# A change to a kernel

A Trainium2 kernel in Tile. Each change is traced through the code before it is run; then its result is given, and at the end why.

## The inputs

From the reference program:

~~~python
D_MODEL = 1024
BATCH = 1
SEQ = 256
DEPTH = 4
N_MIXERS = 3
N_LAYERS_A = (DEPTH + 2) // 3
N_LAYERS_B = (DEPTH + 1) // 3
N_LAYERS_C = DEPTH // 3
HEAD_DIM = 64
ROT_DIM = HEAD_DIM // 4
ROPE_THETA = 500000.0
NORM_EPS = 1e-6
NEG_INF = -1e30
Q_BLOCK = 128
DIFF_HEADS = D_MODEL // (2 * HEAD_DIM)
DIFF_QK_WIDTH = DIFF_HEADS * 2 * HEAD_DIM
DIFF_V_DIM = 2 * HEAD_DIM
DIFF_SUBLN_EPS = 1e-5
MOBA_HEADS = D_MODEL // HEAD_DIM
MOBA_BLOCK = 256
MOBA_TOPK = 3
NSA_HEADS = D_MODEL // HEAD_DIM
NSA_GROUPS = NSA_HEADS // 4
NSA_REP = NSA_HEADS // NSA_GROUPS
NSA_Q_BLOCK = 64
CMP_LEN = 32
CMP_STRIDE = 16
CMP_HIDDEN = 4 * HEAD_DIM
SLC_BLOCK = 64
SLC_TOPK = 16
WINDOW = 512
FORCED_SCORE = 1e9
NSA_KV_WIDTH = NSA_GROUPS * HEAD_DIM
NSA_IN_WIDTH = NSA_HEADS * HEAD_DIM + 6 * NSA_KV_WIDTH + 3 * NSA_HEADS
D_FF = 2816
kernel_name = "hybrid_diff_moba_nsa_macaron_trunk"
_drawn_inputs = setup_inputs
def setup_inputs(seed: int = 0) -> dict:
    key = jax.random.key(seed)
    ks = jax.random.split(key, 15)
    def nrm(k, shape):
        return jax.random.normal(k, shape, jnp.float32)
    def w(k, shape, fan_in):
        return nrm(k, shape) * fan_in ** -0.5
    return {
        "x": nrm(ks[0], (BATCH, SEQ, D_MODEL)),
        "norm_g": 1.0 + 0.05 * nrm(ks[1], (DEPTH, 6, D_MODEL)),
        "ffn_w_in": w(ks[2], (DEPTH, 2, D_MODEL, 2 * D_FF), D_MODEL),
        "ffn_w_out": w(ks[3], (DEPTH, 2, D_FF, D_MODEL), D_FF),
        "diff_w_in": w(ks[4], (N_LAYERS_A, D_MODEL, 3 * DIFF_QK_WIDTH), D_MODEL),
        "diff_w_out": w(ks[5], (N_LAYERS_A, DIFF_HEADS * DIFF_V_DIM, D_MODEL), DIFF_HEADS * DIFF_V_DIM),
        "diff_lambda": 0.1 * nrm(ks[6], (N_LAYERS_A, 4, HEAD_DIM)),
        "diff_subln": 1.0 + 0.05 * nrm(ks[7], (N_LAYERS_A, DIFF_V_DIM)),
        "moba_w_in": w(ks[8], (N_LAYERS_B, D_MODEL, 3 * MOBA_HEADS * HEAD_DIM), D_MODEL),
        "moba_w_out": w(ks[9], (N_LAYERS_B, MOBA_HEADS * HEAD_DIM, D_MODEL), MOBA_HEADS * HEAD_DIM),
        "nsa_w_in": w(ks[10], (N_LAYERS_C, D_MODEL, NSA_IN_WIDTH), D_MODEL),
        "nsa_w_out": w(ks[11], (N_LAYERS_C, NSA_HEADS * HEAD_DIM, D_MODEL), NSA_HEADS * HEAD_DIM),
        "nsa_cmp_pe": 0.2 * nrm(ks[12], (N_LAYERS_C, 2, CMP_LEN, HEAD_DIM)),
        "nsa_cmp_w1": w(ks[13], (N_LAYERS_C, 2, CMP_LEN * HEAD_DIM, CMP_HIDDEN), CMP_LEN * HEAD_DIM),
        "nsa_cmp_w2": w(ks[14], (N_LAYERS_C, 2, CMP_HIDDEN, HEAD_DIM), CMP_HIDDEN),
    }
def setup_inputs(seed=0):
    import zlib
    import numpy as np
    out = dict(_drawn_inputs(seed))
    spreads = {}
    factors = {}
    for name, (base, spread) in spreads.items():
        noise = np.random.default_rng([zlib.crc32(name.encode()), seed]).standard_normal(out[name].shape)
        drawn = base * np.exp(spread * noise) if base else spread * noise
        out[name] = jnp.asarray(drawn.astype(out[name].dtype))
    for name, factor in factors.items():
        out[name] = (out[name] * factor).astype(out[name].dtype)
    return out
~~~

## The kernel

This version passes the check below. Parts that the changes do not touch are left out, as marked.

~~~python
import math
from contextlib import ExitStack
import numpy as np
import concourse.bass as bass
import concourse.tile as tile
from concourse import mybir
F32 = mybir.dt.float32
F32R = mybir.dt.float32r
AF = mybir.ActivationFunctionType
ALU = mybir.AluOpType
AX = mybir.AxisListType
PSUM = bass.MemoryType.PSUM
P = 128
S = 256
NT = S // P
D = 1024
KD = D // P
DEPTH = 4
DH = 64
NPAIR = D // P
D_FF = 2816
ROT = 16
# ... lines 23 to 25 left out
SCALE = DH ** -0.5
NSA_IN = 2608
CMP_LEN = 32
CMP_STRIDE = 16
NC_CMP = S // CMP_STRIDE - 1
CMP_HID = 256
NGRP = 4
IN_NAMES = ["x", "norm_g", "ffn_w_in", "ffn_w_out", "diff_w_in", "diff_w_out", "diff_lambda",
            "diff_subln", "moba_w_in", "moba_w_out", "nsa_w_in", "nsa_w_out", "nsa_cmp_pe",
            "nsa_cmp_w1", "nsa_cmp_w2", "rope"]
class Trunk:
    def __init__(self, tc, ctx, a):
        self.tc, self.nc, self.a = tc, tc.nc, a
        pool = lambda name, bufs, **k: ctx.enter_context(tc.tile_pool(name=name, bufs=bufs, **k))
        self.const = pool("const", 1)
        self.raw = pool("raw", 3)
        self.wt = pool("wt", 4)
        self.xp = pool("xp", 2)
        self.work = pool("work", 1)
        self.small = pool("small", 4)
        self.mm = pool("mm", 2, space=PSUM)
# ... lines 47 to 52 stand in the diff
        self.h = []
        for t in range(NT):
            h = c.tile([P, D], F32, name=f"h{t}")
            nc.sync.dma_start(h, self.a["x"][0, t * P:(t + 1) * P, :])
            self.h.append(h)
        self.ident = c.tile([P, P], F32, name="ident")
# ... lines 59 to 63 left out
    def attn_consts(self):
# ... lines 65 to 69 left out
        self.cmask = c.tile([P, NT, CMP_STRIDE], F32, name="cmask")
        nc.gpsimd.memset(self.cmask, 0.0)
        for t in range(NT):
            nc.gpsimd.affine_select(out=self.cmask[:, t], in_=self.cmask[:, t], compare_op=ALU.is_ge, fill=NEG,
                                    base=t * P - CMP_LEN + 1, pattern=[[-CMP_STRIDE, CMP_STRIDE]],
# ... lines 75 to 79 left out
        self.rope_t = c.tile([P, NT, 2 * ROT], F32, name="rope_t")
# ... lines 81 to 84 left out
    def power(self, v, n=1):
        r = self.stat(n)
        src = self.negh if n == 1 else self.negh.to_broadcast([P, n])
        self.nc.gpsimd.tensor_tensor(r, v, src, op=ALU.pow)
        return r
    def unit(self, W, r0, nk, c0, w, home=None):
        nc = self.nc
        self.n += 1
        raw = self.raw.tile([P, nk, w], F32, tag="raw", name=f"raw{self.n}")
        nc.sync.dma_start(raw, W[r0:r0 + nk * P, c0:c0 + w].rearrange("(k p) n -> p k n", p=P))
        return self.split_unit(raw, nk, w, home or self.wt)
    def split_unit(self, raw, nk, w, home):
        nc = self.nc
        hi = home.tile([P, nk, w], F32R, tag="hi", name=f"hi{self.n}")
        lo = home.tile([P, nk, w], F32R, tag="lo", name=f"lo{self.n}")
        nc.scalar.copy(hi, raw)
        nc.vector.tensor_tensor(lo, raw, hi.bitcast(F32), op=ALU.subtract)
        return hi, lo, nk, w
    def product(self, out, x, units, first=True, last=True, cols=None):
        nc = self.nc
        steps = []
        for kt, (hi, lo, nk, w) in units:
            s = slice(0, w) if cols is None else cols
            for k in range(nk):
                steps += [(x[0][:, kt + k, :], hi[:, k, s]), (x[0][:, kt + k, :], lo[:, k, s]),
                          (x[1][:, kt + k, :], hi[:, k, s])]
        for i, (l, r) in enumerate(steps):
            nc.tensor.matmul(out, l, r, start=first and i == 0, stop=last and i == len(steps) - 1)
    def hilo(self, src, hi, lo):
        self.nc.scalar.copy(hi, src)
        self.nc.vector.tensor_tensor(lo, src, hi.bitcast(F32), op=ALU.subtract)
    def bcast_row(self, row, tag):
        self.n += 1
        g = self.work.tile([P, row.shape[-1]], F32, tag=tag, name=f"{tag}{self.n}")
        self.nc.sync.dma_start(g, row[None, :].to_broadcast([P, row.shape[-1]]))
        return g
    def xprep(self, t, gpre):
# ... lines 122 to 124 left out
        xh = self.xp.tile([P, KD, P], F32R, tag="xh", name=f"xh{self.n}")
        xl = self.xp.tile([P, KD, P], F32R, tag="xl", name=f"xl{self.n}")
# ... lines 127 to 164 left out
        for _ in self.out_steps(y, x, units, first, last):
            pass
    def out_steps(self, y, x, units, first, last):
        nc = self.nc
        steps = [(kt + k, u, k) for kt, u in units for k in range(u[2])]
        for i, (kt, (hi, lo, _, _), k) in enumerate(steps):
# ... lines 171 to 182 left out
    def ffn(self, l, f, X, end):
        nc = self.nc
        with self.tc.tile_pool(name=f"ffn{l}{f}", bufs=2, reuse_waits="tile") as pool, \
                self.tc.tile_pool(name=f"wo{l}{f}", bufs=3, reuse_waits="tile") as wo:
            w_in, w_out = self.a["ffn_w_in"][l, f], self.a["ffn_w_out"][l, f]
            chunks = [(c, min(512, D_FF - c)) for c in range(0, D_FF, 512)]
# ... lines 189 to 194 left out
            def gate_up(j):
                c0, w = chunks[j]
                ug = in_units(c0, w)
                uu = in_units(D_FF + c0, w)
                order = [(0, 0), (1, 0), (0, 1), (1, 1)] if j == 0 else [(0, 0), (0, 1), (1, 0), (1, 1)]
                sl = {}
                for which, t in order:
                    ps = self.mm.tile([P, 512], F32, tag="mm", name=f"ps{l}{f}_{j}_{which}{t}")
                    self.product(ps[:, :w], X[t][0], uu if which else ug)
                    if which == 0:
                        sl[t] = pool.tile([P, 512], F32, tag="sl", name=f"sl{l}{f}_{j}_{t}")
                        nc.scalar.activation(sl[t][:, :w], ps[:, :w], AF.Silu, scale=X[t][1])
                    else:
                        g = pool.tile([P, 512], F32, tag="g", name=f"g{l}{f}_{j}_{t}")
                        nc.vector.scalar_tensor_tensor(g[:, :w], ps[:, :w], X[t][1], sl[t][:, :w],
                                                       op0=ALU.mult, op1=ALU.mult)
                        G[j, t] = g
            def turn(j, t):
                n = chunks[j][1] // P
                g = G.pop((j, t))
                tp = self.tp.tile([P, 4, P], F32, tag="tp", name=f"tpg{l}{f}_{j}_{t}")
                for k in range(n):
                    nc.tensor.transpose(tp[:, k, :], g[:, k * P:(k + 1) * P], self.ident)
                gh = pool.tile([P, 4, P], F32R, tag="gh", name=f"gh{l}{f}_{j}_{t}", bufs=4)
                gl = pool.tile([P, 4, P], F32R, tag="gl", name=f"gl{l}{f}_{j}_{t}", bufs=4)
                self.hilo(tp[:, :n], gh[:, :n], gl[:, :n])
                G[j, t] = (gh, gl)
            def out_units(j):
                c0, w = chunks[j]
                return [(k, self.unit(w_out, c0 + k * P, 2, 0, D, wo)) for k in range(0, w // P, 2)]
            def out(j, t, units):
                if y[t] is None:
                    y[t] = self.ybanks(t)
                self.out_product(t, y[t], G.pop((j, t)), units, j == 0, j == len(chunks) - 1)
            last = len(chunks) - 1
            for j in range(len(chunks)):
                gate_up(j)
                turn(j, 0)
# ... lines 233 to 235 left out
                turn(j, 1)
                if j == last:
                    u2 = out_units(j)
                    out(j, 0, u2)
                    end(0, y[0])
                if j:
                    out(j - 1, 1, u)
                if j == last:
                    out(j, 1, u2)
                    end(1, y[1])
    def attention(self, l, X, end):
        kind, j = l % 3, l // 3
        with self.tc.tile_pool(name=f"attn{l}", bufs=2, reuse_waits="tile") as pool:
# ... lines 249 to 252 left out
            self.oT = []
            for t in range(NT):
                oh = pool.tile([P, KD, P], F32R, name=f"oh{l}_{t}", bufs=1)
                ol = pool.tile([P, KD, P], F32R, name=f"ol{l}_{t}", bufs=1)
                self.oT.append((oh, ol))
            w_out = self.a[("diff_w_out", "moba_w_out", "nsa_w_out")[kind]][j]
            units = {}
            y = [None, None]
            def load(k):
                units[k] = (k, self.unit(w_out, k * P, 2, 0, D))
            def out(t, ks, first, last):
                if y[t] is None:
                    pool, tag = ((self.mm, "mm"), (self.yy, "yy"))[t]
                    self.n += 1
                    y[t] = [pool.tile([P, 512], F32, tag=tag, name=f"y{self.n}_{t}_{b}") for b in range(2)]
                return self.out_steps(y[t], self.oT[t], [units[k] for k in ks], first, last)
            def early():
# ... lines 270 to 277 stand in the diff
            for _ in main:
                pass
            load(4)
            load(6)
            if kind == 0:
                self.drain(out(1, (0, 2), True, False))
                self.subln()
            self.drain(out(0, (4, 6), False, True))
# ... lines 286 to 328 stand in the diff
        x = self.pool.tile([P, heads, dup, DH], F32, tag="nat", name=f"nat{self.n}")
        src = ps.rearrange("p (h d) -> p h d", d=DH)
        for i in range(dup):
            self.nc.scalar.activation(x[:, :, i, :], src, AF.Copy, scale=r)
        return x
    def rope(self, x, t):
        g = self.nc.gpsimd
        n, half = x.shape[1], ROT // 2
        self.n += 1
        s = self.pool.tile([P, n, ROT], F32, tag="rot", name=f"rot{self.n}")
        tab = lambda a, b: self.rope_t[:, t, None, a:b].to_broadcast([P, n, b - a])
        g.tensor_tensor(s[:, :, :half], x[:, :, half:ROT], tab(ROT, ROT + half), op=ALU.mult)
        g.tensor_tensor(s[:, :, half:], x[:, :, :half], tab(ROT + half, 2 * ROT), op=ALU.mult)
        g.tensor_tensor(x[:, :, :ROT], x[:, :, :ROT], tab(0, ROT), op=ALU.mult)
        g.tensor_tensor(x[:, :, :ROT], x[:, :, :ROT], s, op=ALU.add)
# ... lines 344 to 347 left out
            self.nc.tensor.transpose(tp[:, k, :], x[:, k * P:(k + 1) * P], self.ident)
        return tp
    def take_q(self, c, X):
        def take(t, ps):
            x = self.natural(ps, X[t][1], 8)
            self.rope(x[:, :, 0, :], t)
# ... lines 354 to 359 stand in the diff
        tp = self.flip(x)
        s = slice(t * P, (t + 1) * P)
        self.nc.vector.tensor_copy(self.kT[:DH, i0:i0 + 4, 0, s], tp[:DH])
        self.nc.scalar.copy(self.kT[DH:, i0:i0 + 4, 1, s], tp[DH:])
    def take_k(self, c, X):
# ... lines 365 to 371 stand in the diff
        nk = P * (t + 1)
        self.n += 1
        ps = self.yy.tile([P, 2, nk], F32, tag="yy", name=f"sc{self.n}")
        nc.tensor.matmul(ps, self.qT[:, i, t * P:(t + 1) * P], self.kT[:, kt, :, :nk], start=True, stop=True)
        e = self.pool.tile([P, 2, nk], F32, tag=f"e{t}", name=f"e{self.n}", bufs=3)
        top, tot = self.stat(2), self.stat(2)
        for c in range(2):
            nc.vector.tensor_tensor_reduce(e[:, c, :], ps[:, c, :], self.mask[:, S - nk:], -SCALE, 3e38,
                                           op0=ALU.add, op1=ALU.min, accum_out=top[:, c:c + 1])
        for c in range(2):
            nc.scalar.activation(e[:, c, :], e[:, c, :], AF.Exp, scale=-1.0, bias=top[:, c:c + 1],
                                 accum_out=tot[:, c:c + 1])
        r = self.stat(2)
        nc.vector.reciprocal(r, tot)
        return e, r
    def turned(self, a0, a1):
# ... lines 388 to 390 left out
        for b, x in enumerate((a0, a1[:, :P], a1[:, P:])):
# ... lines 392 to 395 left out
    def pipeline(self, jobs, lag=2):
        held = {}
        for s in range(len(jobs) + lag):
            if s >= lag:
                held[s - lag] = jobs[s - lag][1](held[s - lag])
            yield
            if s < len(jobs):
                held[s] = jobs[s][0]()
            yield
# ... lines 405 to 413 stand in the diff
                if coef is not None:
                    nc.vector.tensor_tensor(r, r, coef[t], op=ALU.mult)
                nc.gpsimd.tensor_tensor(p, p, r[:, :, None].to_broadcast(list(p.shape)), op=ALU.mult)
                e.append(p)
            return e
# ... lines 419 to 424 stand in the diff
            o = self.o
            if more:
                more(o)
            for c in range(2):
                nc.tensor.matmul(o, v(0, c), aT[c][:, :2, :], start=first and c == 0, stop=False,
                                 skip_group_check=True)
                nc.tensor.matmul(o[:, P:], v(1, c), aT[c][:, 2, :], start=False, stop=last and c == 1,
                                 skip_group_check=True)
            if last:
# ... lines 434 to 439 stand in the diff
        W = self.a["moba_w_in"][j]
        vz = self.pool.tile([P, NT, NPAIR, 3, DH], F32, name=f"vz{l}", bufs=1)
        nc.gpsimd.memset(vz, 0.0)
        def take_v(c):
# ... lines 444 to 462 stand in the diff
        init = 0.8 - 0.6 * math.exp(-0.3 * l)
        v = pool.tile([P, NT, D], F32, name=f"v{l}", bufs=1)
        lam = pool.tile([P, 2, 2, DH], F32, name=f"lam{l}", bufs=1)
        nc.sync.dma_start(lam, self.a["diff_lambda"][j].rearrange("(a b) d -> a b d", a=2)[None]
                          .to_broadcast([P, 2, 2, DH]))
        prod = pool.tile([P, 2, DH], F32, name=f"prod{l}", bufs=1)
        nc.vector.tensor_tensor(prod, lam[:, :, 0, :], lam[:, :, 1, :], op=ALU.mult)
        ex = self.stat(2)
        nc.vector.tensor_reduce(ex, prod, op=ALU.add, axis=AX.X)
        nc.scalar.activation(ex, ex, AF.Exp)
        nlam = pool.tile([P, 1], F32, name=f"nlam{l}", bufs=1)
        nc.vector.tensor_scalar(nlam, ex[:, 1:2], ex[:, 0:1], -init, op0=ALU.subtract, op1=ALU.add)
        gsub = pool.tile([P, 1], F32, name=f"gsub{l}", bufs=1)
        nc.sync.dma_start(gsub, self.a["diff_subln"][j][:, None])
        gs = pool.tile([P, 1], F32, name=f"gs{l}", bufs=1)
        nc.vector.tensor_scalar(gs, gsub, 1.0 - init, None, op0=ALU.mult)
        ready = []
# ... lines 480 to 485 stand in the diff
                i, on = ready.pop(0)
                tp = self.flip(on.rearrange("p t h d -> p (t h d)"))
                for t in range(NT):
                    oh, ol = self.oT[t]
                    src = tp[:, 2 * t:2 * t + 2, :]
# ... lines 491 to 499 stand in the diff
                    nr = self.stat()
                    nc.vector.tensor_scalar(nr, r[:, 1:2], nlam, None, op0=ALU.mult)
                    nc.gpsimd.tensor_tensor(e[:, 1, :], e[:, 1, :], nr.to_broadcast([P, e.shape[2]]), op=ALU.mult)
                    nc.vector.scalar_tensor_tensor(e[:, 0, :], e[:, 0, :], r[:, 0:1], e[:, 1, :],
                                                   op0=ALU.mult, op1=ALU.add)
                    a.append(e[:, 0, :])
                return a
            def turn(a):
                if i % 2:
# ... lines 509 to 514 stand in the diff
                    self.o = self.yy.tile([P, NT, 2, P], F32, tag="yy", name=f"o{self.n}")
                o, vs = self.o, slice(i * P, (i + 1) * P)
                nc.tensor.matmul(o[:, 0, s, :], aT[:, 0, :], v[:, 0, vs], start=True, stop=True)
                nc.tensor.matmul(o[:, 1, s, :], aT[:, 1, :], v[:, 0, vs], start=True, stop=False)
                nc.tensor.matmul(o[:, 1, s, :], aT[:, 2, :], v[:, 1, vs], start=False, stop=True)
                if s == 0:
                    return
# ... lines 522 to 527 left out
                nc.vector.tensor_scalar(ms, ssq, 1.0 / P, SUBLN_EPS, op0=ALU.mult, op1=ALU.add)
                r = self.power(ms, 4)
                on = pool.tile([P, NT, 2, P], F32, tag="on", name=f"on{self.n}")
                nc.vector.tensor_tensor(on.rearrange("p t h d -> p (t h) d"), o4,
                                        r[:, :, None].to_broadcast([P, 4, P]), op=ALU.mult)
                ready.append((i - 1, on))
            return begin, turn, end
        return self.three(W, X, take_v, [job(i) for i in range(NPAIR)], early)
    def nsa(self, l, j, X, early):
        nc, pool, a = self.nc, self.pool, self.a
        W = a["nsa_w_in"][j]
        kc0, ks0, kw0 = D, D + 512, D + 1024
        nb = CMP_STRIDE
        vz = pool.tile([P, NT, 2, 2 * NGRP + 1, DH], F32, name=f"vz{l}", bufs=1)
        nc.gpsimd.memset(vz, 0.0)
        gates = pool.tile([P, NT, 3, 2 * NPAIR], F32, name=f"gates{l}", bufs=1)
        kc, vc = [self.work.tile([P, NGRP, S], F32, tag=tag, name=f"{tag}c{l}") for tag in ("xg", "yg")]
        for x in (kc, vc):
            nc.gpsimd.memset(x[DH:, :, S - nb:], 0.0)
        def blocks(dst, x, t):
            tp = self.flip(x.rearrange("p h u d -> p (h u d)"))
            n = P - nb
            nc.vector.tensor_copy(dst[:DH, :, t * P:(t + 1) * P], tp[:DH])
            if t == 0:
                nc.scalar.copy(dst[DH:, :, :n], tp[DH:, :, nb:])
            else:
                nc.scalar.copy(dst[DH:, :, n:n + P], tp[DH:])
        def turning(ps, t):
            x = self.natural(ps, X[t][1], NGRP, 2)
# ... lines 557 to 559 left out
        def values(branch, t, ps):
            src = ps.rearrange("p (g d) -> p g d", d=DH)
            nc.scalar.activation(vz[:, t, branch, 1::2, :], src, AF.Copy, scale=X[t][1])
        def take_c(t, ps):
            k = turning(ps[:, :256], t)
            v = self.natural(ps[:, 256:], X[t][1], NGRP, 2)
            def later():
                blocks(kc, k, t)
                blocks(vc, v, t)
            return later
        def take_k(branch, t, ps):
            x = turning(ps, t)
            return lambda: self.put_k(x.rearrange("p h u d -> p (h u d)"), branch * NGRP, t)
        def take_s(t, ps):
            values(0, t, ps[:, 256:])
            return take_k(0, t, ps[:, :256])
        def take_w(t, ps):
            values(1, t, ps[:, :256])
            nr = self.stat()
            nc.vector.tensor_scalar(nr, X[t][1], -1.0, None, op0=ALU.mult)
            gt = gates[:, t].rearrange("p c h -> p h c")
            nc.scalar.activation(gt, ps[:, 256:].rearrange("p (h c) -> p h c", c=3), AF.Exp, scale=nr)
            gt = gates[:, t]
            nc.vector.tensor_scalar(gt, gt, 1.0, None, op0=ALU.add)
# ... lines 584 to 597 stand in the diff
            es = []
            for t in range(NT):
                self.n += 1
                ps = self.yy.tile([P, 4, 2, DH], F32, tag="yy", name=f"pc{self.n}")
                for k in range(4):
                    i = 2 * g0 + k
                    nc.tensor.matmul(ps[:, k], self.qT[:, i, t * P:(t + 1) * P], kcb[:, i // 2],
                                     start=True, stop=True)
                e = pool.tile([P, 8, 2 * nb], F32, tag="ec", name=f"ec{self.n}")
                nc.gpsimd.memset(e, 0.0)
                s = e[:, :, :nb]
                nc.vector.tensor_tensor(s, ps[:, :, :, :nb].rearrange("p a b n -> p (a b) n"),
                                        self.cmask[:, t, None, :].to_broadcast([P, 8, nb]), op=ALU.add)
                top, tot, r = self.stat(8), self.stat(8), self.stat(8)
                nc.vector.tensor_reduce(top, s, op=ALU.max, axis=AX.X)
                nc.vector.tensor_tensor(s, s, top[:, :, None].to_broadcast([P, 8, nb]), op=ALU.subtract)
                nc.scalar.activation(s, s, AF.Exp, scale=SCALE)
                nc.vector.tensor_reduce(tot, s, op=ALU.add, axis=AX.X)
                nc.vector.reciprocal(r, tot)
                nc.vector.tensor_tensor(r, r, gates[:, t, 0, 4 * g0:4 * g0 + 8], op=ALU.mult)
                nc.vector.tensor_tensor(s, s, r[:, :, None].to_broadcast([P, 8, nb]), op=ALU.mult)
                es.append(e)
            return es
        def comp_turn(es):
            pT = self.work.tile([P, 2, S], F32, tag="junk", name=f"pT{self.n}")
            for t, e in enumerate(es):
# ... lines 624 to 628 left out
            return pT
        def job(i, b):
            g = i // 2
            def v(kt, c):
                return vz[:, kt, b, 2 * g + 1 - c:2 * g + 3 - c, :].rearrange("p u d -> p (u d)")
            def more(o):
# ... lines 635 to 644 stand in the diff
                if at == (0, 1):
                    comp[half] = comp_turn(comp[half])
# ... lines 647 to 653 stand in the diff
    def cmp_blocks(self, l, j, kc, vc):
        nc, a = self.nc, self.a
        nb = CMP_STRIDE
        self.n += 1
        raw = self.raw.tile([P, 2048], F32, tag="raw", name=f"room{self.n}")
        room = {
            "pe": raw[:nb, :256].rearrange("p (c u d) -> p c u d", c=2, u=2),
            "w2": raw[:, 256:768].rearrange("p (c k u d) -> p c k u d", c=2, k=2, u=2),
            "hid": raw[:, 768:1024],
            "e": raw[:, 1024:1280],
            "hk": raw[:, 1280:1408].rearrange("p (k x) -> p k x", k=2),
            "peT": raw[:, 1408:1440].rearrange("p (c l) -> p c l", c=2),
        }
        pe, peT = room["pe"], room["peT"]
        nc.sync.dma_start(pe, a["nsa_cmp_pe"][j].rearrange("c (u l) d -> l c u d", u=2))
        for u in range(2):
            nc.sync.dma_start(room["w2"][:, :, :, u, :], a["nsa_cmp_w2"][j].rearrange("c (k p) d -> p c k d", p=P))
        tp = self.tp.tile([P, 4, P], F32, tag="tp", name=f"tppe{l}")
# ... lines 672 to 706 stand in the diff
        tp = self.tp.tile([P, 4, P], F32, tag="tp", name=f"tph{l}")
        hv = self.work.tile([P, 2, NGRP, 4, 2 * nb], F32, tag="xg", name=f"hv{l}")
        nc.gpsimd.memset(hv, 0.0)
        for k in range(2):
            nc.tensor.transpose(tp[:, k, :], hid[:, k * P:(k + 1) * P], self.ident)
        nc.scalar.copy(hk, tp[:, :2, :DH])
        for k in range(2):
            for r in range(4):
                nc.vector.tensor_copy(hv[:, k, :, r, :nb], tp[:, k, DH:].rearrange("p (g n) -> p g n", n=nb))
        room["hv"] = hv
    def cmp_out(self, l, room):
        nc, nb = self.nc, CMP_STRIDE
        w2, hk, hv = room["w2"], room["hk"], room["hv"]
        kcb = self.pool.tile([P, NGRP, 2, DH], F32, name=f"kcb{l}", bufs=1)
        vcb = self.work.tile([P, NGRP, 2, P], F32, tag="yg", name=f"vcb{l}")
        nc.gpsimd.memset(kcb, 0.0)
        nc.gpsimd.memset(vcb, 0.0)
        ps = self.yy.tile([P, NGRP, nb], F32, tag="yy", name=f"pk{l}")
        for k in range(2):
            nc.tensor.matmul(ps, w2[:, 0, k].rearrange("p u d -> p (u d)"), hk[:, k, :], start=k == 0, stop=k == 1)
        nc.vector.tensor_copy(kcb[:DH, :, 0, :nb], ps[:DH])
        nc.vector.tensor_copy(kcb[DH:, :, 1, :nb], ps[DH:])
        ps = self.yy.tile([P, NGRP, P], F32, tag="yy", name=f"pv{l}")
        for g in range(NGRP):
# ... lines 731 to 733 left out
        for r in range(4):
            p, d = slice(32 * r, 32 * r + 32), slice(r % 2 * DH, r % 2 * DH + DH)
            nc.vector.tensor_copy(vcb[p, :, r // 2, d], ps[p, :, d])
        return kcb, vcb
    def run(self, phases):
        a = self.a
        state = {}
        def prep(i, t):
            l, kind, f = phases[i]
            k = {("ffn", 0): 0, ("attn", 0): 2, ("ffn", 1): 4}[kind, f]
            if t == 0:
                state["gpre"] = self.bcast_row(a["norm_g"][l, k], "gpre")
            state.setdefault("X", [None, None])[t] = self.xprep(t, state["gpre"])
        for t in range(NT):
            prep(0, t)
        for i, (l, kind, f) in enumerate(phases):
            X = list(state["X"])
            k = {("ffn", 0): 1, ("attn", 0): 3, ("ffn", 1): 5}[kind, f]
            gpost = self.bcast_row(a["norm_g"][l, k], "gpost")
            def end(t, y):
                self.finish(t, y, gpost, kind == "ffn")
                if i + 1 < len(phases):
                    prep(i + 1, t)
                else:
                    self.nc.sync.dma_start(a["out"][0, t * P:(t + 1) * P, :], self.h[t])
            if kind == "ffn":
                self.ffn(l, f, X, end)
            else:
                self.attention(l, X, end)
PHASES = [(l, k, f) for l in range(DEPTH) for k, f in (("ffn", 0), ("attn", 0), ("ffn", 1))]
def rope_table():
    half = ROT // 2
    inv = np.float32(500000.0) ** (-np.arange(half, dtype=np.float32) / np.float32(half))
# ... lines 767 to 769 left out
def program(tc, args, phases=PHASES):
    with ExitStack() as ctx:
        tr = Trunk(tc, ctx, args)
        if any(k == "attn" for _, k, _ in phases):
# ... lines 774 to 789 left out
~~~

## The check

Each version is built for the chip and then run in the instruction-level simulator with its race detector on. The run must end, and the outputs must be finite and agree with the reference within bounds. A version can fail by a data race, a semaphore race, a deadlock, NaN or inf, wrong values, a read of memory that it has not written, or a refusal by the build. The simulator fills memory that was never written with NaN and refuses most reads of bytes that still belong to an earlier tile. Tile gives a tile its slot at its first write; tiles of one tag take their slots in the order in which the code first writes them, while other ready work may be reordered; a deadlock over slots is found when the kernel is built. The race detector takes semaphore waits and drains, with what follows from them, as order. Queue order serves between TensorE's matmuls and transposes, except in the row-tile case below; on another engine it does not order a compute instruction's write after an earlier compute instruction's read, whatever the distance. It also counts as data races, when nothing orders them, two engines on one PSUM bank and 32-partition quadrant, reads included; two matmuls from different row tiles of one tiling mode into one bank and quadrant; and two Pool instructions in which different Q7 cores both read or both write the same 16 partitions, the cores being counted from each operand's start partition. A wait on an engine's compute instruction covers its earlier compute instructions. Most reads of SBUF or PSUM bytes last written under another tensor's name are refused, padding included.

## Change 1, to the kernel above

~~~diff
--- before.py
+++ after.py
@@ -47,6 +47,7 @@
         self.tp = pool("tp", 2, space=PSUM)
         self.yy = pool("yy", 4, space=PSUM)
         self.n = 0
+        self.later, self.done = None, set()
         self.consts()
     def consts(self):
         nc, c = self.nc, self.const
@@ -270,8 +271,13 @@
                 load(0)
                 load(2)
                 yield
-                yield from out(0, (0, 2), True, False)
+                for i, _ in enumerate(out(0, (0, 2), True, False)):
+                    while i < 3 and ("o", i + 1) not in self.done:
+                        yield
+                    yield
+            self.done = set()
             main, side, quota = getattr(self, ("diff", "moba", "nsa")[kind])(l, j, X, early)
+            self.main = main
             for s, _ in enumerate(side):
                 for _ in range(quota(s)):
                     next(main, None)
@@ -286,43 +292,34 @@
             end(0, y[0])
             self.drain(out(1, (4, 6) if kind == 0 else (0, 2, 4, 6), kind != 0, True))
             end(1, y[1])
+    def until(self, *marks):
+        while not self.done.issuperset(marks):
+            next(self.main)
     def drain(self, g):
         for _ in g:
             pass
-    def products(self, W, X, chunks, pair_first=False):
-        units = {}
-        def load(c):
-            if c < len(chunks) and c not in units:
-                c0, w, nk, _ = chunks[c]
-                units[c] = [(k, self.unit(W, k * P, nk, c0, w)) for k in range(0, KD, nk)]
-        order = [(c, t) for c in range(len(chunks)) for t in range(NT)]
-        if pair_first:
-            order[1], order[2] = order[2], order[1]
-        load(0)
-        wait = None
-        for c, t in order:
-            load(c)
-            if not pair_first or c:
-                load(c + 1)
-            w, take = chunks[c][1], chunks[c][3]
+    def chunk(self, W, X, c0, w, nk, take):
+        units = []
+        def load():
+            units.extend((k, self.unit(W, k * P, nk, c0, w)) for k in range(0, KD, nk))
+        def run(t):
             self.n += 1
             ps = self.mm.tile([P, 512], F32, tag="mm", name=f"pw{self.n}")
-            yield from self.steps(ps[:, :w], X[t][0], units[c])
-            later = take(t, ps[:, :w])
-            if wait:
-                wait()
-                yield
-            wait = later
-        if wait:
+            yield from self.steps(ps[:, :w], X[t][0], units)
+            self.flush(take(t, ps[:, :w]))
             yield
-            wait()
-    def steps(self, out, x, units):
+        return load, run
+    def flush(self, later=None):
+        if self.later:
+            self.later()
+        self.later = later
+    def steps(self, out, x, units, first=True, last=True):
         nc = self.nc
         todo = [(kt + k, u, k) for kt, u in units for k in range(u[2])]
         for i, (kt, (hi, lo, _, w), k) in enumerate(todo):
-            nc.tensor.matmul(out, x[0][:, kt, :], hi[:, k, :], start=i == 0, stop=False)
+            nc.tensor.matmul(out, x[0][:, kt, :], hi[:, k, :], start=first and i == 0, stop=False)
             nc.tensor.matmul(out, x[0][:, kt, :], lo[:, k, :], start=False, stop=False)
-            nc.tensor.matmul(out, x[1][:, kt, :], hi[:, k, :], start=False, stop=i == len(todo) - 1)
+            nc.tensor.matmul(out, x[1][:, kt, :], hi[:, k, :], start=False, stop=last and i == len(todo) - 1)
             yield
     def natural(self, ps, r, heads, dup=1):
         self.n += 1
@@ -354,6 +351,7 @@
             def later():
                 tp = self.flip(x.rearrange("p h u d -> p (h u d)"))
                 self.nc.scalar.copy(self.qT[:, 4 * c:4 * c + 4, t * P:(t + 1) * P], tp)
+                self.done.add(("q", c, t))
             return later
         return take
     def put_k(self, x, i0, t):
@@ -365,7 +363,10 @@
         def take(t, ps):
             x = self.natural(ps, X[t][1], 8)
             self.rope(x[:, :, 0, :], t)
-            return lambda: self.put_k(x.rearrange("p h u d -> p (h u d)"), 4 * c, t)
+            def later():
+                self.put_k(x.rearrange("p h u d -> p (h u d)"), 4 * c, t)
+                self.done.add(("k", c, t))
+            return later
         return take
     def scores(self, i, kt, t):
         nc = self.nc
@@ -405,9 +406,10 @@
             if s >= lag:
                 jobs[s - lag][2](held.pop(s - lag))
             yield
-    def mix(self, i, kt, v, coef=None, first=True, last=True, more=None):
+    def mix(self, i, kt, v, marks, vmarks=(), coef=None, first=True, last=True, more=None):
         nc = self.nc
         def begin():
+            self.until(*marks)
             e = []
             for t in range(NT):
                 p, r = self.scores(i, kt, t)
@@ -419,6 +421,7 @@
         def turn(e):
             return [self.turned(e[0][:, c, :], e[1][:, c, :]) for c in range(2)]
         def end(aT):
+            self.until(*vmarks)
             if first:
                 self.n += 1
                 self.o = self.yy.tile([P, S], F32, tag="yy", name=f"o{self.n}")
@@ -434,6 +437,7 @@
                 for t in range(NT):
                     oh, ol = self.oT[t]
                     self.hilo(o[:, t * P:(t + 1) * P], oh[:, i, :], ol[:, i, :])
+                self.done.add(("o", i))
         return begin, turn, end
     def moba(self, l, j, X, early):
         nc = self.nc
@@ -444,19 +448,42 @@
             def take(t, ps):
                 src = ps.rearrange("p (i e d) -> p i e d", e=2, d=DH)
                 nc.scalar.activation(vz[:, t, 4 * c:4 * c + 4, 0:3:2, :], src, AF.Copy, scale=X[t][1])
+                self.done.add(("v", c, t))
             return take
         def job(i):
-            return self.mix(i, i, lambda kt, c: vz[:, kt, i, c:c + 2, :].rearrange("p u d -> p (u d)"))
+            return self.mix(i, i, lambda kt, c: vz[:, kt, i, c:c + 2, :].rearrange("p u d -> p (u d)"),
+                            *self.marks(i))
         return self.three(W, X, take_v, [job(i) for i in range(NPAIR)], early)
+    def marks(self, i):
+        c = i // 4
+        return [(x, c, t) for x in "qk" for t in range(NT)], [("v", c, t) for t in range(NT)]
     def three(self, W, X, take_v, jobs, early):
-        def chunks(c):
-            return [(c * 512, 512, 4, self.take_q(c, X)), (D + c * 512, 512, 4, self.take_k(c, X)),
-                    (2 * D + c * 512, 512, 4, take_v(c))]
+        qkv = [[self.chunk(W, X, c * 512, 512, 4, self.take_q(c, X)),
+                self.chunk(W, X, D + c * 512, 512, 4, self.take_k(c, X)),
+                self.chunk(W, X, 2 * D + c * 512, 512, 4, take_v(c))] for c in range(2)]
         def main():
-            yield from self.products(W, X, chunks(1))
+            (lq, q), (lk, k), (lv, v) = qkv[1]
+            yield from q(0)
+            lk()
+            yield from q(1)
+            yield from k(0)
+            lv()
+            yield from k(1)
+            yield from v(0)
+            yield from v(1)
             yield from early()
-        self.drain(self.products(W, X, chunks(0), True))
-        return main(), self.pipeline(jobs), lambda s: 3 + (s + 1) % 2 if s < 13 else 1 if s < 21 else s % 2
+        (lq, q), (lk, k), (lv, v) = qkv[0]
+        lq()
+        lk()
+        self.drain(q(0))
+        self.drain(k(0))
+        self.drain(q(1))
+        lv()
+        self.drain(k(1))
+        self.drain(v(0))
+        qkv[1][0][0]()
+        self.drain(v(1))
+        return main(), self.pipeline(jobs), lambda s: 3 + (s + 1) % 2 if s < 13 else 2 if s in (13, 16) else 1 if s < 21 else s % 2
     def diff(self, l, j, X, early):
         nc, pool = self.nc, self.pool
         W = self.a["diff_w_in"][j]
@@ -480,6 +507,7 @@
         def take_v(c):
             def take(t, ps):
                 nc.scalar.activation(v[:, t, c * 512:(c + 1) * 512], ps, AF.Copy, scale=X[t][1])
+                self.done.add(("v", c, t))
             return take
         def subln():
             while ready:
@@ -491,9 +519,12 @@
                     nc.scalar.activation(oh[:, i:i + 2, :], src, AF.Copy, scale=gs)
                     nc.vector.scalar_tensor_tensor(ol[:, i:i + 2, :], src, gs, oh[:, i:i + 2, :].bitcast(F32),
                                                    op0=ALU.mult, op1=ALU.subtract)
+                self.done.update((("o", i), ("o", i + 1)))
         self.subln = subln
         def job(i):
+            marks, vmarks = self.marks(i)
             def begin():
+                self.until(*marks)
                 a = []
                 for t in range(NT):
                     e, r = self.scores(i, i, t)
@@ -509,6 +540,7 @@
                     subln()
                 return self.turned(*a)
             def end(aT):
+                self.until(*vmarks)
                 s = i % 2
                 if s == 0:
                     self.n += 1
@@ -584,14 +616,34 @@
             nc.vector.reciprocal(gt, gt)
             if t == 0:
                 nc.vector.tensor_scalar(gt[:, 0], gt[:, 0], self.seen, None, op0=ALU.mult)
-        first = [(kc0, 512, 4, take_c), (ks0, 512, 4, take_s)]
-        self.drain(self.products(W, X, first, True))
+        lc, pc = self.chunk(W, X, kc0, 512, 4, take_c)
+        ls, ps = self.chunk(W, X, ks0, 512, 4, take_s)
+        lq, pq = self.chunk(W, X, 0, 512, 4, self.take_q(0, X))
+        lk, pk = self.chunk(W, X, kw0, 256, 8, lambda t, p: take_k(1, t, p))
+        lw, pw = self.chunk(W, X, kw0 + 256, 304, 4, take_w)
+        lr, pr = self.chunk(W, X, 512, 512, 4, self.take_q(1, X))
+        lc()
+        ls()
+        self.drain(pc(0))
+        self.drain(ps(0))
+        self.drain(pc(1))
+        lq()
+        self.drain(ps(1))
+        self.drain(pq(0))
         room = self.cmp_blocks(l, j, kc, vc)
-        self.drain(self.products(W, X, [(0, 512, 4, self.take_q(0, X))]))
-        self.cmp_hidden(l, j, room)
-        self.drain(self.products(W, X, [(kw0, 256, 8, lambda t, ps: take_k(1, t, ps))]))
+        self.cmp_load(j, 0, room)
+        self.drain(pq(1))
+        lk()
+        self.cmp_hidden(0, room)
+        self.drain(pk(0))
+        self.cmp_load(j, 1, room)
+        self.drain(pk(1))
+        lw()
+        self.cmp_hidden(1, room)
+        self.drain(pw(0))
         self.cmp_turn(l, room)
-        self.drain(self.products(W, X, [(kw0 + 256, 304, 4, take_w)]))
+        lr()
+        self.drain(pw(1))
         kcb, vcb = self.cmp_out(l, room)
         comp = {}
         def compressed(g0):
@@ -635,10 +687,12 @@
                 nc.tensor.matmul(o, vcb[:, g, i % 2, :], comp[g // 2][:, g % 2, :], start=False, stop=False,
                                  skip_group_check=True)
             coef = [gates[:, t, 1 + b, 2 * i:2 * i + 2] for t in range(NT)]
-            begin, turn, end = self.mix(i, NGRP * b + g, v, coef, b == 0, b == 1, more if b == 1 else None)
+            begin, turn, end = self.mix(i, NGRP * b + g, v, [("q", i // 4, t) for t in range(NT)], (), coef,
+                                        b == 0, b == 1, more if b == 1 else None)
             half, at = i // 4, (i % 4, b)
             def begin2():
                 if at == (0, 0):
+                    self.until(*[("q", half, t) for t in range(NT)])
                     comp[half] = compressed(2 * half)
                 return begin()
             def turn2(e):
@@ -647,7 +701,10 @@
                 return turn(e)
             return begin2, turn2, end
         def main():
-            yield from self.products(W, X, [(512, 512, 4, self.take_q(1, X))])
+            yield from pr(0)
+            yield from pr(1)
+            self.flush()
+            yield
             yield from early()
         jobs = [job(i, b) for i in range(NPAIR) for b in range(2)]
         return main(), self.pipeline(jobs), lambda s: s % 4 != 3 if s < 25 else s >= 30 and s % 5 == 0
@@ -672,35 +729,38 @@
         for c in range(2):
             nc.tensor.transpose(tp[:, c, :nb], pe[:, c].rearrange("l u d -> l (u d)"), self.ident[:nb, :nb])
         nc.vector.tensor_copy(peT, tp[:, :2, :nb])
-        xh = self.wt.tile([P, nb, P], F32R, tag="hi", name=f"xbh{l}")
-        xl = self.wt.tile([P, nb, P], F32R, tag="lo", name=f"xbl{l}")
         for c, x in enumerate((kc, vc)):
-            x = x.rearrange("p g (n l) -> p g n l", l=nb)
-            for g in range(NGRP):
-                nc.vector.tensor_tensor(x[:, g], x[:, g], peT[:, c, None, :].to_broadcast([P, nb, nb]), op=ALU.add)
-                s = slice(c * DH + g * nb, c * DH + (g + 1) * nb)
-                self.hilo(x[:, g].rearrange("p n l -> p l n"), xh[:, :, s], xl[:, :, s])
-        room["x"] = xh, xl
+            x = x.rearrange("p g (n l) -> p (g n) l", l=nb)
+            nc.vector.tensor_tensor(x, x, peT[:, c, None, :].to_broadcast([P, NGRP * nb, nb]), op=ALU.add)
+            x = x.rearrange("p m l -> p l m")
+            m = slice(c * DH, (c + 1) * DH)
+            for u, (xh, xl) in enumerate(self.oT):
+                self.hilo(x[:, 8 * u:8 * u + 8, :], xh[:, :, m], xl[:, :, m])
         return room
-    def cmp_hidden(self, l, j, room):
-        nc = self.nc
-        hid, e = room["hid"], room["e"]
-        for c in range(2):
-            ps = self.mm.tile([P, 512], F32, tag="mm", name=f"psh{l}_{c}")
-            W1 = self.a["nsa_cmp_w1"][j, c].rearrange("(u l d) f -> u d l f", u=2, d=DH)
-            units = []
-            for k in range(0, CMP_STRIDE, 8):
-                self.n += 1
-                raw = self.raw.tile([P, 8, CMP_HID], F32, tag="raw", name=f"raw{self.n}")
-                for u in range(2):
-                    nc.sync.dma_start(raw[u * DH:(u + 1) * DH], W1[u, :, k:k + 8, :])
-                units.append((k, self.split_unit(raw, 8, CMP_HID, self.wt)))
-            self.drain(self.steps(ps[:, :CMP_HID], room["x"], units))
-            s = slice(c * DH, (c + 1) * DH)
-            nc.scalar.activation(e[s], ps[s, :CMP_HID], AF.Exp, scale=-1.0)
-            nc.vector.tensor_scalar(e[s], e[s], 1.0, None, op0=ALU.add)
-            nc.vector.reciprocal(e[s], e[s])
-            nc.vector.tensor_tensor(hid[s], ps[s, :CMP_HID], e[s], op=ALU.mult)
+    def cmp_load(self, j, c, room):
+        nc = self.nc
+        W1 = self.a["nsa_cmp_w1"][j, c].rearrange("(u l d) f -> u d l f", u=2, d=DH)
+        units = []
+        for k in range(0, CMP_STRIDE, 8):
+            self.n += 1
+            raw = self.raw.tile([P, 8, CMP_HID], F32, tag="raw", name=f"raw{self.n}")
+            for u in range(2):
+                nc.sync.dma_start(raw[u * DH:(u + 1) * DH], W1[u, :, k:k + 8, :])
+            units.append(self.split_unit(raw, 8, CMP_HID, self.wt))
+        room["w1", c] = units
+    def cmp_hidden(self, c, room):
+        nc = self.nc
+        self.n += 1
+        ps = self.mm.tile([P, 512], F32, tag="mm", name=f"psh{self.n}")
+        for u in range(2):
+            self.drain(self.steps(ps[:, :CMP_HID], self.oT[u], [(0, room["w1", c][u])], u == 0, u == 1))
+        self.flush()
+        s = slice(c * DH, (c + 1) * DH)
+        hid, e = room["hid"][s], room["e"][s]
+        nc.scalar.activation(e, ps[s, :CMP_HID], AF.Exp, scale=-1.0)
+        nc.vector.tensor_scalar(e, e, 1.0, None, op0=ALU.add)
+        nc.vector.reciprocal(e, e)
+        nc.vector.tensor_tensor(hid, ps[s, :CMP_HID], e, op=ALU.mult)
     def cmp_turn(self, l, room):
         nc, nb = self.nc, CMP_STRIDE
         hid, hk = room["hid"], room["hk"]
~~~

### Trace

1. The hunks in order.
   - `__init__` adds `self.later` and `self.done`.
   - `early` gates the w_out steps on `("o", i + 1)`. `attention` resets `done` and stores `self.main`.
   - `until` is new. `products` becomes `chunk` (a load/run pair) plus `flush`. `steps` gains `first`/`last`.
   - `take_q`, `take_k`, `take_v`, `subln` and `mix` add marks. `begin`/`end` call `until`.
   - `three` places its loads by hand (tags raw, hi, lo, mm) and alters the quota.
   - `nsa` interleaves projections with the compression MLP.
   - `cmp_blocks` puts the block operands in `self.oT` instead of `wt`. `cmp_hidden` splits into `cmp_load` and `cmp_hidden`.

2. Weight slots in `three`: `wt` has 4 bufs for hi and 4 for lo, and a 512-wide chunk with nk=4 takes two. The prologue fills q=1,2 and k=3,4, runs q(0), k(0), q(1), then `lv()` writes 5,6. Both q readers are already in the code, so 1,2 can be released. k(1) and v(0) run, then chunk 1's `lq` writes 7,8 over k's slots, whose last reader was k(1). In `main`, `lk()` follows q(0) and takes v's slots (v(1) has been issued). `lv()` follows q(1) and takes 7,8. `load(0)`/`load(2)` take k's slots after k(1), and `load(4)`/`load(6)` take v's. No first write depends on a reader issued behind it.

3. Weight slots in `nsa`: c=1,2 and s=3,4. `lq` (5,6) comes after pc(1). `cmp_load(j, 0)` (7,8) comes after ps(1). `lk` (9, a single [P,8,256] unit) comes after pq(1). `cmp_load(j, 1)` (10,11) comes with 7,8 finished by `cmp_hidden(0)`; only 9 is live. `lw` (12,13) comes after pk(1), so 10 to 13 are live, exactly four. `lr` (14,15) comes after `cmp_hidden(1)`, so 12 to 15 are live. The bound of four holds everywhere.

4. Can the `raw` tag with 3 bufs stall, given that `room` lives until `cmp_out`? Every other raw tile is read only by its own `split_unit`, so two slots circulate beside it. Slots come from the free ones, so room's slot is never demanded.

5. Deferred callbacks: `self.flush(take(t, ps[:, :w]))` evaluates the new take first and then runs the old later, the order of the removed `later = take(...)`, `wait()`. The prologue of `three` ends with v takes returning None, so k(1)'s later runs at v(0)'s flush and nothing is left. In `nsa`, c1's later runs in ps(1)'s flush, so kc and vc are complete before `cmp_blocks`. s1's later runs in pq(0), pq(0)'s in pq(1), pq(1)'s in `cmp_hidden(0)`, pk(0)'s in pk(1), and pk(1)'s in `cmp_hidden(1)`. The printed part of `take_w` returns nothing, and in `main` `self.flush()` follows `pr(1)`. Each attention therefore starts with `later` None.

6. Does the `nat` tag (2 bufs) hold too much? c0 takes two tiles and s0's third waits for c0's transposes. Those need neither s0's `nat` tile nor anything behind it: they are ready PE work. c1 then takes two more, as in the old pair_first order. The new pq(0) take adds one tile while s1's is pending, which is two. Across `cmp_blocks` only pq(0)'s tile is pending. This closes.

7. `until` could meet StopIteration if a mark never comes. In `three`, each run yields 9 times: q 1-18, k 19-36, v 37-54. k(1)'s mark falls at next 45. Job 4 begins at side index 13. The quotas before it sum to 7·4 + 6·3 = 46, so nothing more is pulled. Job 4's end is at index 20, and the sum through 19 is 46+2+1+1+2+1+1+1 = 55, past 54. Were it short, `next(self.main)` would simply advance. `main` never calls `until`, so no generator re-enters itself.

8. `early` issues step 0 before any test of `("o", 0)`. Is oT[:, 0] written by then? In `three`, next 55 loads and next 56 issues step 0, reached at side index 20. In moba, job 0 ends at index 8. In diff, pair 0 is appended at job 1's end (index 11) and `subln` runs at job 3's turn (index 15). Step 1 needs o1, set with o0. Step 2 needs o2: job 5's turn at index 21 sets it, and the `while` holds the step otherwise. Step 0 is safe by the count.

9. The same for nsa: pr(0), pr(1) and the flush are 19 nexts, load 20, step 0 at 21. Indices 0 to 24 give 25−6 = 19, so q marks of half 1 are set at 24, before job 8 begins at 25. Next 20 is at 30 and 21 at 35. `("o", 0)` comes with job 1's end at index 11, and `("o", 3)` with job 7's end at 29. Step 0 cannot read the compression data still in oT.

10. New use of oT as operand: `x.rearrange("p g (n l) -> p (g n) l")` has g stride 256 = 16·16, so (g n) is uniform at step 16. m = 16g+n in half c reproduces the old column c·64 + g·16 + n. oT[u] receives l = 8u..8u+7 as [P,8,64], for c = 0 and 1, so all 128 columns of all 8 rows of hi and lo are written before `cmp_hidden`. W1's unit u holds k = 8u..8u+7 and is passed with kt=0. Rows match.

11. Accumulation in `psh`: u=0 gives start at its first matmul and no stop; u=1 gives start False and stop at its last. No other group goes into that mm tile between them. `first_mm` marks only the first, which the Trainium skill's PSUM page requires for a chain. The flush comes after the group and uses its own tp bank.

12. oT is later overwritten by `hilo` in job 1's end. Tile tracks that write after the `cmp_hidden` matmul reads, under the same tile name, and both precede it in code order.

13. `work` tags: `hv` reuses xg and `vcb` reuses yg. Readers of kc and vc end in `cmp_blocks`. The y[0] pair takes both mm banks only after all projection runs, because `early` is last in `main`. The `hid` and `e` slices on 64 partitions keep starts 0 and 64, and ScalarE and VectorE read PSUM legally.

14. Signatures: `mix(i, kt, v, marks, vmarks, coef, first, last, more)` receives `[...], (), coef, b == 0, b == 1, more`. moba unpacks two lists. `cmp_blocks` keeps its arguments, and the calls to `cmp_load` and `cmp_hidden` match their new ones. The bodies of `stat` and `turned` are left out, but their use per job is unchanged.

15. No fault was found. SBUF does not grow. The riskiest new access is the ungated step 0 of `early` on oT[:, 0], which would read compression leftovers or unwritten bytes. The quota count closes it, index 20 against 8 or 15, and 35 against 11. Slot pressure at four live wt tiles is next, closed by the placement of `lw()` and `lr()`. The forecast is a pass, with some residue for slot scheduling.

Verdict before the run: it passes the check (chance of passing: 87 in 100).

### Result

The version passed the check.

## Why change 1 passed

A near version read memory that it had not written, or went out of bounds:

~~~text
RuntimeError: Attempt to read data for sbuf tensor v0_1511 (id: 227) accessed memory that's potentially conflicting with
  - hi53_1347 (line 99, 
~~~

From that version to this one (the hunks that bear on the fault; 12 others are left out):

~~~diff
--- before.py
+++ after.py
@@ -48,5 +48,5 @@
         self.yy = pool("yy", 4, space=PSUM)
         self.n = 0
-        self.later = None
+        self.later, self.done = None, set()
         self.consts()
     def consts(self):
@@ -272,6 +272,11 @@
                 load(2)
                 yield
-                yield from out(0, (0, 2), True, False)
+                for i, _ in enumerate(out(0, (0, 2), True, False)):
+                    while i < 3 and ("o", i + 1) not in self.done:
+                        yield
+                    yield
+            self.done = set()
             main, side, quota = getattr(self, ("diff", "moba", "nsa")[kind])(l, j, X, early)
+            self.main = main
             for s, _ in enumerate(side):
                 for _ in range(quota(s)):
@@ -288,4 +293,7 @@
             self.drain(out(1, (4, 6) if kind == 0 else (0, 2, 4, 6), kind != 0, True))
             end(1, y[1])
+    def until(self, *marks):
+        while not self.done.issuperset(marks):
+            next(self.main)
     def drain(self, g):
         for _ in g:
@@ -464,5 +484,5 @@
         qkv[1][0][0]()
         self.drain(v(1))
-        return main(), self.pipeline(jobs), lambda s: 3 + (s + 1) % 2 if s < 13 else 1 if s < 22 else s % 2
+        return main(), self.pipeline(jobs), lambda s: 3 + (s + 1) % 2 if s < 13 else 2 if s in (13, 16) else 1 if s < 21 else s % 2
     def diff(self, l, j, X, early):
         nc, pool = self.nc, self.pool
@@ -488,4 +508,5 @@
             def take(t, ps):
                 nc.scalar.activation(v[:, t, c * 512:(c + 1) * 512], ps, AF.Copy, scale=X[t][1])
+                self.done.add(("v", c, t))
             return take
         def subln():
@@ -517,4 +541,5 @@
                 return self.turned(*a)
             def end(aT):
+                self.until(*vmarks)
                 s = i % 2
                 if s == 0:
~~~

In `three`, `end` of job 4 is the first to read chunk 1 of V: `v[:, 0, vs]` and `v[:, 1, vs]`, columns 512 to 639. These reads must be issued after both `take_v` copies. Each run takes 9 nexts, so `v(1)` covers nexts 46 to 54, and its `take` runs only on the 54th.

Job 4's `end` comes just before side index 20. Indices 0 to 12 pull 7·4 + 6·3 = 46. The near version's `1 if s < 22` adds 7 by index 19, giving 53. The matmuls of `v(1)` are issued, but its copy into `v[:, 1, 512:1024]` is not. A dependency tracker orders only writes already issued, so the read meets a previous owner's bytes. The message names `v0_1511` over `hi53_1347`. It names no reading instruction, so the t = 1 read in job 4 is the likely one.

Here `2 if s in (13, 16)` lifts the total to 55. Independently, `self.until(*vmarks)` in `end` pulls `self.main` until `("v", 1, 0)` and `("v", 1, 1)` are in `done`, and `take_v` adds each mark only after issuing its copy. The rule comes from the check and its message: most reads of bytes still belonging to an earlier tile are refused. The count comes from the code.

On a chip. No chip run of this version is shown, and a pass in the simulator leaves that open.

The trace in hindsight. The forecast was right. Step 7 decided it: 55 pulls before job 4's `end` against 54 needed, with `until` advancing `main` "Were it short". The near version's 53 is exactly that short case, though step 15 ranked the ungated first step of `early` above it. Steps 8 and 9 recount correctly: next 56 at index 20, and next 21 at index 35. The result settles the open doubts about slot scheduling in steps 3, 4 and 6. Step 14 rested on left-out bodies of `stat` and `turned`; step 5 relied on the printed part of `take_w`.

To carry over. When projection work is interleaved with its consumers by a hand-set quota, count the pulls issued before each chunk's first reader against the pull that issues the last copy into that chunk, and check whether a mark forces it.
